# A change to a kernel

A Trainium2 kernel in Tile. Each change is traced through the code before it is run; then its result is given, and at the end why.

## The inputs

From the reference program:

~~~python
D_MODEL = 1024
BATCH = 1
SEQ = 128
DEPTH = 2
DEC_BATCH = 1
DEC_SEQ = 512
PAST_LEN = 128
GRID_W = 64
HEAD_DIM = 64
N_Q_HEADS = 8
N_KV_HEADS = 2
Q_PER_KV = N_Q_HEADS // N_KV_HEADS
ATTN_W = N_Q_HEADS * HEAD_DIM
KV_W = N_KV_HEADS * HEAD_DIM
POOL_W = D_MODEL // 4
POOL_GROUPS = 4
POOL_GW = POOL_W // POOL_GROUPS
POOL_WINDOWS = (2, 4, 8, 16)
CONV_W = D_MODEL // 4
CONV_K = 3
N_BRANCH = 3
FFN_HIDDEN = -(-8 * D_MODEL // (3 * 256)) * 256
Q_BLOCK = 128
ROPE_THETA = 10000.0
ROPE_FREQS = HEAD_DIM // 4
EPS = 1e-6
OFF_CB = POOL_W
OFF_CC = OFF_CB + CONV_W
OFF_CH = OFF_CC + CONV_W
OFF_Q = OFF_CH + CONV_W
OFF_K = OFF_Q + ATTN_W
OFF_V = OFF_K + KV_W
OFF_G = OFF_V + KV_W
IN_W = OFF_G + N_BRANCH * D_MODEL
kernel_name = "hybrid_diffusion_pool_conv_gqa_step"
_drawn_inputs = setup_inputs
def setup_inputs(seed: int = 0) -> dict:
    key = jax.random.key(seed)
    ks = jax.random.split(key, 32)
    f = jnp.float32
    n = lambda i, shape, s: jax.random.normal(ks[i], shape, f) * s
    D = D_MODEL
    return {
        'x_prompt': n(0, (BATCH, SEQ, D), 1.0),
        'x_sample': n(1, (DEC_BATCH, DEC_SEQ, D), 1.0),
        'cache_k': n(2, (DEC_BATCH, DEPTH, PAST_LEN, N_KV_HEADS, HEAD_DIM), 1.0),
        'cache_v': n(3, (DEC_BATCH, DEPTH, PAST_LEN, N_KV_HEADS, HEAD_DIM), 1.0),
        'c': n(4, (DEC_BATCH, D), 1.0),
        'c_ctx': n(5, (D,), 1.0),
        'norm1_g': 1.0 + n(6, (DEPTH, D), 0.02),
        'norm2_g': 1.0 + n(7, (DEPTH, D), 0.02),
        'w_ada': n(8, (DEPTH, D, 6 * D), 0.5 * D ** -0.5),
        'b_ada': n(9, (DEPTH, 6 * D), 0.02),
        'w_in': n(10, (DEPTH, D, IN_W), D ** -0.5),
        'w_pool': n(11, (DEPTH, POOL_GROUPS, POOL_GW, POOL_GW), POOL_GW ** -0.5),
        'pool_scale': 1.0 + n(12, (DEPTH, POOL_W), 0.02),
        'conv_w': n(13, (DEPTH, CONV_K, CONV_W), CONV_K ** -0.5),
        'q_norm_g': 1.0 + n(14, (DEPTH, HEAD_DIM), 0.02),
        'k_norm_g': 1.0 + n(15, (DEPTH, HEAD_DIM), 0.02),
        'w_br_pool': n(16, (DEPTH, POOL_W, D), POOL_W ** -0.5),
        'w_br_conv': n(17, (DEPTH, CONV_W, D), CONV_W ** -0.5),
        'w_br_attn': n(18, (DEPTH, ATTN_W, D), ATTN_W ** -0.5),
        'w_o': n(19, (DEPTH, D, D), D ** -0.5),
        'w_gate': n(20, (DEPTH, D, FFN_HIDDEN), D ** -0.5),
        'w_up': n(21, (DEPTH, D, FFN_HIDDEN), D ** -0.5),
        'w_down': n(22, (DEPTH, FFN_HIDDEN, D), FFN_HIDDEN ** -0.5),
        'final_g': 1.0 + n(23, (D,), 0.02),
    }
def setup_inputs(seed=0):
    import zlib
    import numpy as np
    out = dict(_drawn_inputs(seed))
    spreads = {}
    factors = {'cache_k': 8.0,
     'cache_v': 8.0,
     'norm1_g': 2.767,
     'norm2_g': 6.676,
     'pool_scale': 8.0,
     'q_norm_g': 8.0,
     'k_norm_g': 7.632,
     'final_g': 8.309}
    for name, (base, spread) in spreads.items():
        noise = np.random.default_rng([zlib.crc32(name.encode()), seed]).standard_normal(out[name].shape)
        drawn = base * np.exp(spread * noise) if base else spread * noise
        out[name] = __import__('jax').numpy.asarray(drawn.astype(out[name].dtype))
    for name, factor in factors.items():
        out[name] = (out[name] * factor).astype(out[name].dtype)
    return out
~~~

## The kernel

This version passes the check below. Parts that the changes do not touch are left out, as marked.

~~~python
from contextlib import ExitStack
import numpy as np
import concourse.bass as bass
import concourse.tile as tile
from concourse import mybir
from concourse._compat import with_exitstack
F32 = mybir.dt.float32
F32R = mybir.dt.float32r
AF = mybir.ActivationFunctionType
ALU = mybir.AluOpType
AX = mybir.AxisListType
PSUM = bass.MemoryType.PSUM
DRAM = bass.MemoryType.DRAM
P = 128
D = 1024
KC = D // P
DEPTH = 2
LAT = 512
CTX = 128
TOK = LAT + CTX
HA = 384
HALF = ((0, HA), (HA, TOK - HA))
PAST = 128
NH = 8
# ... lines 25 to 28 left out
GROUPS = ((0, 8), (8, 8), (16, 6))
# ... lines 30 to 32 left out
NADA = 6 * D // P
B_K, B_V, B_Q, B_POOL, B_CC, B_CH, B_CB, B_G = 0, 1, 2, 6, 8, 10, 12, 14
V_N1, V_N2, V_ADA, V_PS, V_CW, V_QG, V_KG = 0, 8, 16, 64, 66, 72, 73
NVEC = 74
PADP = 8
POOLW = PADP + LAT + 2 * PADP + CTX + PADP
# ... lines 39 to 44 left out
WHOLE = ((0, LAT, 0), (LAT, CTX, 1))
# ... lines 46 to 52 left out
class _Pace:
# ... lines 54 to 57 left out
    def spawn(self, gen, delay=0.0):
        k = _Task(gen)
        k.due = self.t + delay
        self.tasks.append(k)
        return k
# ... lines 63 to 79 left out
    def need(self, k, n=None):
        while not k.done and (n is None or k.progress < n):
            self.step(k)
# ... lines 83 to 86 left out
def tile_backbone(ctx: ExitStack, tc: tile.TileContext, a: dict):
    nc = tc.nc
    const = ctx.enter_context(tc.tile_pool(name="const", bufs=1))
    big = ctx.enter_context(tc.tile_pool(name="big", bufs=12))
    att_p = ctx.enter_context(tc.tile_pool(name="att_p", bufs=1))
    wr_p = ctx.enter_context(tc.tile_pool(name="wr_p", bufs=2))
    wh_p = ctx.enter_context(tc.tile_pool(name="wh_p", bufs=3))
    wl_p = ctx.enter_context(tc.tile_pool(name="wl_p", bufs=3))
    tmp = ctx.enter_context(tc.tile_pool(name="tmp", bufs=3))
    two = ctx.enter_context(tc.tile_pool(name="two", bufs=2))
# ... lines 97 to 101 left out
    def nm(s):
        uid[0] += 1
        return f"{s}_{uid[0]}"
    def bigt(s, dt=F32R):
        return big.tile([P, 4, TOK], dt, tag="g", name=nm(s))
    def tt(s, dt=F32):
        return tmp.tile([P, TOK], dt, tag="t", name=nm(s))
    def t2(s, tag="z"):
        return two.tile([P, TOK], F32, tag=tag, name=nm(s))
    def tp(s, dt=F32):
        return pad.tile([P, POOLW], dt, tag="u", name=nm(s))
    def smt(s, w=16):
        return sml.tile([P, w], F32, tag="s" + str(w), name=nm(s))
    def pst(s):
        return ps_p.tile([P, 1024], F32, tag="ps", name=nm(s))
    def toks(ps, c0=0, n=TOK):
        return ps[:, PO + c0 : PO + c0 + n]
    pace = _Pace()
    COL = 1 / 2.4
    def matmul(out, lhsT, rhs, start, stop, passes=1):
        nc.tensor.matmul(out, lhsT=lhsT, rhs=rhs, start=start, stop=stop)
        pace.spent(passes * max(rhs.shape[-1] if len(rhs.shape) == 2 else rhs.shape[-1] * rhs.shape[-2], 128) * COL)
# ... lines 124 to 137 stand in the diff
    gains = [const.tile([P, 4, KC], F32, name=f"gain{l}") for l in range(DEPTH)]
    junk = const.tile([P, 512], F32, name="junk")
    def vcol(l, i, n=1):
# ... lines 141 to 157 stand in the diff
        nc.sync.dma_start(out=w, in_=a["w_ada"][l, m])
        s = state["s"]
# ... lines 160 to 170 stand in the diff
        sc = (1, 4)[which] * KC
        for v in range(2):
            nc.vector.scalar_tensor_tensor(
                gains[l][:, 2 * which + v, :], mods[l][:, v, sc : sc + KC], 1.0,
                vcol(l, (V_N1, V_N2)[which], KC), op0=ALU.add, op1=ALU.mult,
            )
    background = []
    def run_background(n=1):
# ... lines 179 to 191 stand in the diff
    def mm_chunk(ps, w, act, nk, half, k, stride=P, off=0):
        hi, lo = w
        c0, n = HALF[half]
        ws = slice(off + k * stride, off + k * stride + P)
        for i, (wt, xt) in enumerate(((hi, act[0]), (lo, act[0]), (hi, act[1]))):
            matmul(
                toks(ps, c0, n), wt[:, ws], chunk(xt, k)[:, c0 : c0 + n],
                k == 0 and i == 0, k == nk - 1 and i == 2,
            )
    def mm_half(ps, w, act, nk, half, stride=P, off=0):
        for k in range(nk):
            mm_chunk(ps, w, act, nk, half, k, stride, off)
    def mm(ps, w, act, nk, stride=P, off=0):
        for half in range(2):
            mm_half(ps, w, act, nk, half, stride, off)
    def split(hi, lo, src, scale=None):
        if scale is None:
            nc.scalar.copy(hi, src)
            nc.vector.tensor_sub(lo, src, hi)
# ... lines 211 to 217 stand in the diff
        if k == 0:
            nc.scalar.activation(acc[:, c], xk, AF.Square)
# ... lines 220 to 226 stand in the diff
        nt = n // P
        ps = pst("psn")
        s0 = 800 + 16 * half
        for i in range(nt):
            matmul(ps[:, s0 + i : s0 + i + 1], acc[:, c0 + i * P : c0 + i * P + P], sel[:, 0:1], True, True)
        ms = smt("ms")
        r = smt("r")
        nc.vector.tensor_scalar(ms[:, :nt], ps[:, s0 : s0 + nt], EPS, None, op0=ALU.add)
        nc.gpsimd.tensor_tensor(r[:, :nt], ms[:, :nt], mhalf[:, :nt], op=ALU.pow)
        yield 1500
        for i in range(nt):
            matmul(
# ... lines 239 to 254 stand in the diff
        c0, n = HALF[half]
        for k in range(KC):
            norm_chunk(l, which, x, rt, h, k, c0, n, SEGS[half])
            yield 700
    def new_h():
        return ((bigt("hh"), bigt("hh")), (bigt("hl"), bigt("hl")))
    def add_gated(l, seg, x, m, ps, segs):
        for s0, n, v in segs:
            xs = chunk(x, m)[:, s0 : s0 + n]
            nc.vector.scalar_tensor_tensor(
# ... lines 265 to 271 stand in the diff
        def part(m, half):
            mm_half(ps[m], w[m], act, nk, half)
            add_gated(l, seg, x, m, ps[m], SEGS[half])
            if acc is not None:
                stat_add(acc, x, m, half)
        def start(m):
            w[m] = units(m)
            ps[m] = pst("psx")
        for m in range(KC - late):
            start(m)
            mm(ps[m], w[m], act, nk)
            add_gated(l, seg, x, m, ps[m], WHOLE)
            if acc is not None:
                for half in range(2):
                    stat_add(acc, x, m, half)
            run_background()
# ... lines 288 to 306 stand in the diff
        for half in range(2):
            for grp in ((0, 1), (2,)):
                if half == 0:
                    ps += [pst(tag) for _ in grp]
                for k in range(KC):
                    pace.need(box[half], k + 2)
                    for u in grp:
                        mm_chunk(ps[u], ws[u], box["h"], KC, half, k)
            pace.need(box[half])
# ... lines 316 to 320 left out
        nc.scalar.activation(z, toks(ps), AF.Identity, scale=gain)
# ... lines 322 to 344 left out
    def load_rope():
        for i, n in enumerate(("cos", "sin")):
            state[n] = tp(n)
            nc.sync.dma_start(out=state[n][:, :LAT], in_=a["rope"][i])
    def new_keys(l):
        kk = [
            [att_p.tile([P, PAST + TOK], F32R, tag=f"k{g}{p}", name=nm("kk")) for p in range(2)]
# ... lines 352 to 358 left out
    def keys(l, kk, ps):
        def new(z):
            nc.gpsimd.dma_start(out=a["new_k"][l], in_=z[:, LAT:TOK])
        def fill(z):
            for g in range(NKV):
                r0, r1 = slice(g * HD, g * HD + HD), slice((1 - g) * HD, (1 - g) * HD + HD)
                hi, lo = kk[g]
# ... lines 366 to 377 left out
    def values(l, vv, ps):
# ... lines 379 to 382 left out
        pt = pst("ptv")
# ... lines 384 to 386 left out
        for g in range(NKV):
            split(vv[:, 1:, g, 0:HD], vv[:, 1:, g, HD:], ptv[:, :, g, :])
    def queries(l, q4, j, ps):
        def fill(z):
            for e in range(2):
                q = chunk(q4, 2 * j + e)
                r0, r1 = slice(e * HD, e * HD + HD), slice((1 - e) * HD, (1 - e) * HD + HD)
                nc.scalar.copy(q[r0, :], z[r0, :])
                nc.vector.tensor_sub(q[r1, :], z[r0, :], q[r0, :])
# ... lines 396 to 405 stand in the diff
            for n, kt in enumerate((hi, lo)):
                matmul(
                    ps[:, hh * P : hh * P + P], chunk(q4, hh)[:, LAT:TOK], kt[:, PAST + LAT :], n == 0, n == 1
                )
        nmx = smt("nmxc")
        sm = smt("smc")
# ... lines 412 to 440 stand in the diff
            for n, pq in enumerate((ph, pl)):
                matmul(
# ... lines 443 to 450 stand in the diff
        for e in range(2):
# ... lines 452 to 458 stand in the diff
            ps = pst("pss")
            for c0, n in HALF:
                for j, kt in enumerate(kk[hh // 4]):
                    matmul(toks(ps, c0, n), qs, kt[:, c0 : c0 + n], j == 0, j == 1)
            st = smt("st", 3)
            nc.vector.tensor_reduce(st[:, 0:1], toks(ps), axis=AX.X, op=ALU.max, negate=True)
            pp = t2("pp", "p")
            nc.scalar.activation(pp, toks(ps), AF.Exp, bias=st[:, 0:1], accum_out=st[:, 1:2])
            nc.vector.reciprocal(st[:, 2:3], st[:, 1:2])
# ... lines 468 to 470 left out
        def flip(i, pp):
            hh, qt = divmod(i, 4)
# ... lines 473 to 475 left out
            fh, fl = heads[hh]
            pt = pst("pst")
# ... lines 478 to 480 left out
            split(fh[:, :, qs], fl[:, :, qs], pt[:, :TOK].rearrange("p (t q) -> p t q", t=5))
        avs = {}
        def values_of(hh):
            c, e = divmod(hh, 2)
            fh, fl = heads.pop(hh)
            po = pst("po")
            for t in range(5):
                for n, f in enumerate((fh, fl)):
                    matmul(
# ... lines 490 to 506 stand in the diff
                flip(i - 1, pps.pop(i - 1))
                yield gap
            if i >= 5 and (i - 5) % 4 == 0:
# ... lines 510 to 516 stand in the diff
        nc.gpsimd.memset(u[:, :PL], 0.0)
        nc.gpsimd.memset(u[:, PL + LAT : PC], 0.0)
        nc.gpsimd.memset(u[:, PC + CTX :], 0.0)
        nc.scalar.copy(u[:, PL : PL + LAT], toks(ps, 0, LAT))
        nc.scalar.copy(u[:, PC : PC + CTX], toks(ps, LAT, CTX))
        cur = tp("sa")
        nxt = tp("sb")
        lo, hi = 1, POOLW
        nc.gpsimd.tensor_add(cur[:, lo:hi], u[:, lo:hi], u[:, lo - 1 : hi - 1])
        step = 1
        for r in ((slice(64, 128),) if i == 0 else (slice(0, 128), slice(0, 128), slice(64, 128))):
            lo, hi = lo + step, hi - step
# ... lines 529 to 536 left out
        for o, n in ((PL, LAT), (PC, CTX)):
            for e, c in ((0, o), (1, o + n - PADP)):
                f = edge[:, (2 * i + e) * PADP : (2 * i + e + 1) * PADP]
                nc.gpsimd.tensor_mul(cur[:, c : c + PADP], cur[:, c : c + PADP], f)
        c = slice(PL, PC + CTX)
# ... lines 542 to 555 stand in the diff
            matmul(ps[:, LAT:TOK], wt, ut[:, PC : PC + CTX], n == 0, n == 2)
        o = tt("po")
# ... lines 558 to 569 stand in the diff
        for c in (0, LAT + 1, CONVW - 1):
            nc.gpsimd.memset(t[:, c : c + 1], 0.0)
        for d0, s0, n in ((1, 0, LAT), (LAT + 2, LAT, CTX)):
            nc.vector.tensor_mul(t[:, d0 : d0 + n], cc[:, s0 : s0 + n], toks(pch, s0, n))
        y = tp("yc")
        n = CONVW - 2
        nc.vector.tensor_scalar(y[:, :n], t[:, 1 : 1 + n], vcol(l, V_CW + 2 + i), None, op0=ALU.mult)
        nc.vector.scalar_tensor_tensor(
            y[:, :n], t[:, 0:n], vcol(l, V_CW + i), y[:, :n], op0=ALU.mult, op1=ALU.add
        )
# ... lines 580 to 593 stand in the diff
        )
        for m in range(KC):
            acc = None
            brw = None
            for b in range(3):
# ... lines 599 to 608 stand in the diff
                if acc is None:
                    acc = tz
                else:
                    e = nc.gpsimd if b == 1 else nc.vector
# ... lines 613 to 618 stand in the diff
        def run(half):
            if half == 0:
                box["r"] = tp("rt")
            rt = box["r"]
# ... lines 623 to 690 stand in the diff
                        mm_chunk(ps[u], ws[u], h, KC, half, k - 2)
        return h, ps
    x = acc = None
# ... lines 694 to 730 stand in the diff
            pools.append(pace.spawn(g, next(g)))
        for i in range(2):
# ... lines 733 to 753 stand in the diff
                nc.scalar.activation(tz, toks(pg), AF.Tanh, scale=0.5)
                nc.vector.scalar_tensor_tensor(tz, tz, 1.0, toks(pg), op0=ALU.add, op1=ALU.mult)
            else:
                nc.vector.tensor_mul(tz, tz, toks(pu))
                split(chunk(u[0], j), chunk(u[1], j), tz, scale=0.5)
        acc = tp("acc")
        nbox = {}
        for gi, (g0, gn) in enumerate(GROUPS):
# ... lines 762 to 768 stand in the diff
                tz = tt("tzf")
                if early and j < 2:
                    pg = early[2 * j]
                else:
                    w = wunit(a["w_gate"][l, g0 + j])
                    pg = pst("psg")
                    mm(pg, w, h, KC)
                hidden(j, pg, None, tz)
# ... lines 777 to 783 left out
                hidden(j, pg, pu, tz)
                run_background()
            last = gi == len(GROUPS) - 1
            if last:
                run_background(len(background))
                if l + 1 < DEPTH:
                    ada_gain(l + 1, 0)
                    ada_gain(l + 1, 1)
# ... lines 792 to 801 stand in the diff
            xs = dr_p.tile([P, KC, TOK], F32, name=f"xs{l}")
            for i in range(2):
                nc.gpsimd.dma_start(out=xs[:, 4 * i : 4 * i + 4, :], in_=x[i])
            xsrc = xs
    pace.drain()
def _tables():
    f32 = np.float32
    ident = np.eye(P, dtype=f32)
    sel = np.zeros((P, 6), f32)
# ... lines 811 to 837 left out
def _layout(i):
    i = {k: np.asarray(v) for k, v in i.items()}
    f32 = np.float32
    def colblocks(w, cols=P):
        d, k, n = w.shape
        w = w.reshape(d, k // P, P, n // cols, cols).transpose(0, 3, 2, 1, 4)
        return np.ascontiguousarray(w.reshape(d, n // cols, P, (k // P) * cols))
    o = dict(_tables())
    x = np.concatenate([i["x_sample"][0], i["x_prompt"][0]], axis=0)
# ... lines 847 to 854 stand in the diff
    order = [
        np.arange(off[5], off[6]), np.arange(off[6], off[7]), np.arange(off[4], off[5]),
        np.arange(off[0], off[1]), np.arange(off[2], off[3]), np.arange(off[3], off[4]),
        np.arange(off[1], off[2]), np.arange(off[7], wi.shape[2]),
    ]
    o["w_in"] = colblocks(wi[:, :, np.concatenate(order)])
    wp = np.zeros((DEPTH, 2, P, P), f32)
# ... lines 862 to 877 left out
    vec = np.zeros((P, DEPTH * NVEC + 3 * KC), f32)
    def cols(v):
        return v.reshape(-1, P).T
    for l in range(DEPTH):
        b = l * NVEC
        vec[:, b + V_N1 : b + V_N1 + 8] = cols(i["norm1_g"][l])
        vec[:, b + V_N2 : b + V_N2 + 8] = cols(i["norm2_g"][l])
        vec[:, b + V_ADA : b + V_ADA + NADA] = cols(i["b_ada"][l])
        vec[:, b + V_PS : b + V_PS + 2] = cols(i["pool_scale"][l])
        vec[:, b + V_CW : b + V_CW + 6] = cols(i["conv_w"][l])
        vec[:, b + V_QG] = np.tile(i["q_norm_g"][l], 2)
        vec[:, b + V_KG] = np.tile(i["k_norm_g"][l], 2)
    vec[:, DEPTH * NVEC : DEPTH * NVEC + KC] = cols(i["final_g"])
    vec[:, DEPTH * NVEC + KC :: 2] = cols(i["c"][0])
# ... lines 892 to 898 stand in the diff
    arrays = {f"in_{n}": np.ascontiguousarray(v) for n, v in _layout(inputs).items()}
    nc = _bacc.Bacc("TRN2", target_bir_lowering=False, num_devices=1)
    args = {}
    for n, v in arrays.items():
        args[n[3:]] = nc.dram_tensor(n, v.shape, mybir.dt.from_np(v.dtype), kind="ExternalInput").ap()
    for n, shape in _OUTS.items():
        args[n] = nc.dram_tensor(f"out_{n}", shape, F32, kind="ExternalOutput").ap()
    with tile.TileContext(nc) as tc:
        with tc.manual_schedule(engines={mybir.EngineType.PE}):
# ... lines 908 to 914 stand in the diff
    ]
    return (
        np.ascontiguousarray(y[LAT:])[None], np.ascontiguousarray(y[:LAT])[None], kv[0], kv[1]
    )
~~~

## The check

Each version is built for the chip and then run in the instruction-level simulator with its race detector on. The run must end, and the outputs must be finite and agree with the reference within bounds. A version can fail by a data race, a semaphore race, a deadlock, NaN or inf, wrong values, a read of memory that it has not written, or a refusal by the build. The simulator fills memory that was never written with NaN and refuses most reads of bytes that still belong to an earlier tile. Tile gives a tile its slot at its first write; tiles of one tag take their slots in the order in which the code first writes them, while other ready work may be reordered; a deadlock over slots is found when the kernel is built.

## Change 1, to the kernel above

~~~diff
--- before.py
+++ after.py
@@ -124,14 +124,17 @@
     def transpose(out, in_):
         nc.tensor.transpose(out, in_, ident)
         pace.spent(107.0)
+    vec = const.tile([P, DEPTH * NVEC + 3 * KC], F32, name="vec")
+    nc.sync.dma_start(out=vec, in_=a["vec"])
+    x_in = (bigt("x", F32), bigt("x", F32))
+    for k in range(KC):
+        nc.sync.dma_start(out=x_in[k // 4][:, k % 4, :], in_=a["xT"][:, k, :])
+    sel = const.tile([P, 6], F32, name="sel")
+    nc.sync.dma_start(out=sel, in_=a["sel"])
     ident = const.tile([P, P], F32, name="ident")
     nc.sync.dma_start(out=ident, in_=a["ident"])
-    sel = const.tile([P, 6], F32, name="sel")
-    nc.sync.dma_start(out=sel, in_=a["sel"])
     edge = const.tile([P, 4 * PADP], F32, name="edge")
     nc.sync.dma_start(out=edge, in_=a["edge"])
-    vec = const.tile([P, DEPTH * NVEC + 3 * KC], F32, name="vec")
-    nc.sync.dma_start(out=vec, in_=a["vec"])
     mhalf = const.tile([P, 16], F32, name="mhalf")
     nc.vector.memset(mhalf, -0.5)
     mods = [const.tile([P, 2, NADA], F32, name=f"mod{l}") for l in range(DEPTH)]
@@ -141,17 +144,16 @@
         return vec[:, l * NVEC + i : l * NVEC + i + n]
     state = {}
     def make_s():
-        s = att_p.tile([P, 2, D], F32, tag="v", name=nm("sbc"))
+        s = [[None, None], [None, None]]
         for v in range(2):
-            src = a["cvec"][v : v + 1, :].to_broadcast([P, D])
-            nc.sync.dma_start(out=s[:, v, :], in_=src)
             for q in range(2):
-                cs = slice(q * 512, q * 512 + 512)
+                t = att_p.tile([P, PAST + TOK], F32, tag=f"k{v}{q}", name=nm("sbc"))[:, :512]
+                src = a["cvec"][v : v + 1, q * 512 : q * 512 + 512].to_broadcast([P, 512])
+                nc.sync.dma_start(out=t, in_=src)
                 th = tt("th")
-                nc.scalar.activation(th[:, :512], s[:, v, cs], AF.Tanh, scale=0.5)
-                nc.vector.scalar_tensor_tensor(
-                    s[:, v, cs], th[:, :512], 1.0, s[:, v, cs], op0=ALU.add, op1=ALU.mult
-                )
+                nc.scalar.activation(th[:, :512], t, AF.Tanh, scale=0.5)
+                nc.vector.scalar_tensor_tensor(t, th[:, :512], 1.0, t, op0=ALU.add, op1=ALU.mult)
+                s[v][q] = t
         state["s"] = s
     def ada_block(l, m):
         w = wr_p.tile([P, D], F32, tag="wr", name=nm("wada"))
@@ -160,11 +162,11 @@
         for v in range(2):
             part = smt("pa", 1)
             nc.vector.tensor_tensor_reduce(
-                out=junk, in0=w[:, 0:512], in1=s[:, v, 0:512], scale=0.5,
+                out=junk, in0=w[:, 0:512], in1=s[v][0], scale=0.5,
                 scalar=vcol(l, V_ADA + m), op0=ALU.mult, op1=ALU.add, accum_out=part,
             )
             nc.vector.tensor_tensor_reduce(
-                out=junk, in0=w[:, 512:1024], in1=s[:, v, 512:1024], scale=0.5,
+                out=junk, in0=w[:, 512:1024], in1=s[v][1], scale=0.5,
                 scalar=part, op0=ALU.mult, op1=ALU.add, accum_out=mods[l][:, v, m : m + 1],
             )
     def ada_gain(l, which):
@@ -179,13 +181,13 @@
         for _ in range(n):
             if background:
                 background.pop(0)()
-    def wunit(src, n=D):
+    def wunit(src, n=D, eng=None):
         raw = wr_p.tile([P, D], F32, tag="wr", name=nm("wr"))
         nc.sync.dma_start(out=raw[:, :n], in_=src)
         hi = wh_p.tile([P, D], F32R, tag="wh", name=nm("wh"))
         lo = wl_p.tile([P, D], F32R, tag="wl", name=nm("wl"))
         nc.scalar.copy(hi[:, :n], raw[:, :n])
-        nc.vector.tensor_sub(lo[:, :n], raw[:, :n], hi[:, :n])
+        (eng or nc.vector).tensor_sub(lo[:, :n], raw[:, :n], hi[:, :n])
         return hi, lo
     def chunk(t, k):
         return t[k // 4][:, k % 4, :]
@@ -211,7 +213,7 @@
         else:
             nc.scalar.activation(hi, src, AF.Copy, scale=scale)
             nc.vector.scalar_tensor_tensor(lo, src, scale, hi, op0=ALU.mult, op1=ALU.subtract)
-    def stat_add(acc, x, k, half):
+    def stat_add(acc, x, k, half, l0=False):
         c0, n = HALF[half]
         c = slice(c0, c0 + n)
         xk = chunk(x, k)[:, c]
@@ -220,7 +222,7 @@
         else:
             sq = tt("sq")
             nc.scalar.activation(sq[:, :n], xk, AF.Square)
-            e = nc.vector if k == KC - 1 else nc.gpsimd
+            e = nc.vector if l0 or k >= KC - 3 else nc.gpsimd
             e.tensor_add(acc[:, c], acc[:, c], sq[:, :n])
     def rstd(rt, acc, half):
         c0, n = HALF[half]
@@ -239,16 +241,20 @@
                 toks(ps, c0 + i * P, P), r[:, i : i + 1].to_broadcast([P, P]), ident, True, True, passes=4
             )
         nc.scalar.copy(rt[:, c0 : c0 + n], toks(ps, c0, n))
-    def norm_chunk(l, which, x, r, h, k, c0, n, segs):
+    def norm_chunk(l, which, x, r, h, k, c0, n, segs, share=True):
         sh = (0, 3)[which] * KC
         t = tt("xr")
-        nc.vector.tensor_mul(t[:, :n], chunk(x, k)[:, c0 : c0 + n], r[:, c0 : c0 + n])
+        odd = share and k % 2 == 1
+        e = nc.gpsimd if odd or not share else nc.vector
+        e.tensor_mul(t[:, :n], chunk(x, k)[:, c0 : c0 + n], r[:, c0 : c0 + n])
         for s0, sn, v in segs:
             sl = t[:, s0 - c0 : s0 - c0 + sn]
-            nc.scalar.activation(
-                sl, sl, AF.Identity,
-                bias=mods[l][:, v, sh + k : sh + k + 1], scale=gains[l][:, 2 * which + v, k : k + 1],
-            )
+            scale = gains[l][:, 2 * which + v, k : k + 1]
+            bias = mods[l][:, v, sh + k : sh + k + 1]
+            if odd:
+                nc.vector.tensor_scalar(sl, sl, scale, bias, op0=ALU.mult, op1=ALU.add)
+            else:
+                nc.scalar.activation(sl, sl, AF.Identity, bias=bias, scale=scale)
         split(chunk(h[0], k)[:, c0 : c0 + n], chunk(h[1], k)[:, c0 : c0 + n], t[:, :n])
     def norm_half(l, which, x, rt, acc, h, half):
         yield from rstd(rt, acc, half)
@@ -265,7 +271,7 @@
                 xs, toks(ps, s0, n), mods[l][:, v, seg * KC + m : seg * KC + m + 1], xs,
                 op0=ALU.mult, op1=ALU.add,
             )
-    def residual(l, seg, x, acc, units, act, nk, norm=None):
+    def residual(l, seg, x, acc, units, act, nk, norm=None, ahead=None):
         late = 3 if acc is not None else 0
         ps = {}
         w = {}
@@ -288,19 +294,20 @@
         for m in range(KC - late, KC):
             start(m)
             part(m, 0)
-            run_background()
+        got = ahead() if ahead else None
         if norm:
             norm(0)
         for m in range(KC - late, KC):
             part(m, 1)
         if norm:
             norm(1)
+        return got
     def start_norm(l, which, x, acc, box):
         box["h"] = new_h()
         def go(half):
             if half == 0:
                 box["r"] = tp("rt")
-            box[half] = pace.spawn(norm_half(l, which, x, box["r"], acc, box["h"], half), 1900.0)
+            box[half] = pace.spawn(norm_half(l, which, x, box["r"], acc, box["h"], half), 2300.0)
         return go
     def first_blocks(box, ws, tag):
         ps = []
@@ -396,10 +403,6 @@
         return head_norm(ps, vcol(l, V_QG), 64.0, lambda z: None, fill)
     ROWS = (slice(0, HD), slice(HD, P))
     def attention_ctx(q4, kk, vv, ao):
-        pts = bigt("ptc")
-        flat = pts.rearrange("p a b -> p (a b)")
-        ph = flat[:, 0:1024].rearrange("p (h q) -> p h q", h=NH)
-        pl = flat[:, 1024:2048].rearrange("p (h q) -> p h q", h=NH)
         ps = pst("psc")
         for hh in range(NH):
             hi, lo = kk[hh // 4]
@@ -412,29 +415,25 @@
         nc.vector.tensor_reduce(
             nmx[:, :NH], ps.rearrange("p (h k) -> p h k", h=NH), axis=AX.X, op=ALU.max, negate=True
         )
-        pps = []
-        for b in range(2):
-            pp = t2("ppc", "p")
-            for i in range(4):
-                hh = 4 * b + i
-                nc.scalar.activation(
-                    pp[:, i * P : i * P + P], ps[:, hh * P : hh * P + P], AF.Exp,
-                    bias=nmx[:, hh : hh + 1], accum_out=sm[:, hh : hh + 1],
-                )
-            nc.vector.reciprocal(sm[:, 8 + 4 * b : 12 + 4 * b], sm[:, 4 * b : 4 * b + 4])
-            for i in range(4):
-                hh = 4 * b + i
-                nc.vector.tensor_scalar(
-                    pp[:, i * P : i * P + P], pp[:, i * P : i * P + P], sm[:, 8 + hh : 9 + hh], None,
-                    op0=ALU.mult,
-                )
-            pps.append(pp)
+        pp = wh_p.tile([P, D], F32, tag="wh", name=nm("ppc"))
+        for hh in range(NH):
+            c = slice(hh * P, hh * P + P)
+            nc.scalar.activation(
+                pp[:, c], ps[:, c], AF.Exp, bias=nmx[:, hh : hh + 1], accum_out=sm[:, hh : hh + 1]
+            )
+        nc.vector.reciprocal(sm[:, 8:16], sm[:, 0:8])
+        for hh in range(NH):
+            c = slice(hh * P, hh * P + P)
+            nc.vector.tensor_scalar(pp[:, c], pp[:, c], sm[:, 8 + hh : 9 + hh], None, op0=ALU.mult)
         yield 5000
         pt = pst("ptc")
         for hh in range(NH):
-            i = hh % 4
-            transpose(pt[:, hh * P : hh * P + P], pps[hh // 4][:, i * P : i * P + P])
-        split(flat[:, 0:1024], flat[:, 1024:2048], pt)
+            transpose(pt[:, hh * P : hh * P + P], pp[:, hh * P : hh * P + P])
+        fh = wh_p.tile([P, D], F32R, tag="wh", name=nm("ptch"))
+        fl = wl_p.tile([P, D], F32R, tag="wl", name=nm("ptcl"))
+        ph = fh.rearrange("p (h q) -> p h q", h=NH)
+        pl = fl.rearrange("p (h q) -> p h q", h=NH)
+        split(fh, fl, pt)
         yield 2600
         po = pst("poc")
         for g in range(NKV):
@@ -443,8 +442,8 @@
                     po[:, g * 512 : g * 512 + 512], vv[:, 5, g, :], pq[:, 4 * g : 4 * g + 4, :],
                     n == 0, n == 1,
                 )
-        sec = tp("secc")
-        av = t2("avc")
+        sec = tt("secc")
+        av = t2("avc", "p")
         s3 = sec[:, :512].rearrange("p (c q) -> p c q", c=4)
         o4 = po.rearrange("p (c e q) -> p c e q", c=4, e=2)
         a3 = av[:, :512].rearrange("p (c q) -> p c q", c=4)
@@ -452,7 +451,7 @@
             nc.scalar.copy(s3[ROWS[0]], o4[ROWS[1], :, e, :])
             nc.vector.tensor_add(a3[ROWS[e]], o4[ROWS[0], :, e, :], s3[ROWS[0]])
         split(ao[0][:, :, LAT:TOK], ao[1][:, :, LAT:TOK], a3)
-    def attention(q4, kk, vv, ao, gap):
+    def attention(q4, kk, vv, ao, gap, ready):
         def scores(i):
             hh, qt = divmod(i, 4)
             qs = chunk(q4, hh)[:, qt * P : qt * P + P]
@@ -490,17 +489,22 @@
                         po[:, :LAT], vv[:, t, hh // 4, :], f[:, t, :], t == 0 and n == 0, t == 4 and n == 1
                     )
             if e == 0:
-                avs[c] = t2("av")
+                avs[c] = att_p.tile([P, LAT], F32, tag="av", name=nm("av"))
             av = avs[c]
-            sec = t2("sec")
+            sec = tt("sec")
             nc.scalar.copy(sec[ROWS[0], :LAT], po[ROWS[1], :LAT])
             nc.vector.tensor_add(av[ROWS[e], :LAT], po[ROWS[0], :LAT], sec[ROWS[0], :LAT])
             if e == 1:
-                split(ao[0][:, c, :LAT], ao[1][:, c, :LAT], av[:, :LAT])
+                split(ao[0][:, c, :LAT], ao[1][:, c, :LAT], av)
         n = 4 * NH
         pps = {}
         for i in range(n + 2):
             if i < n:
+                if i % 8 == 0:
+                    while len(ready) <= 2 + i // 8:
+                        yield gap
+                    for t in ready[: 3 + i // 8]:
+                        pace.need(t)
                 pps[i] = scores(i)
                 yield gap
             if 0 <= i - 1 < n:
@@ -510,7 +514,7 @@
                 values_of((i - 5) // 4)
                 yield gap
     def pool(l, h, i, pc):
-        w = wunit(a["w_in"][l, B_POOL + i])
+        w = wunit(a["w_in"][l, B_POOL + i], eng=nc.gpsimd)
         ps = pst("psu")
         mm(ps, w, h, KC)
         u = tp("u")
@@ -542,14 +546,15 @@
         nc.vector.scalar_tensor_tensor(
             u[:, c], cur[:, c], sel[:, 4 + i : 5 + i], u[:, c], op0=ALU.mult, op1=ALU.subtract
         )
+        uh = tp("uh", dt=F32R)
+        ul = tp("ul", dt=F32R)
+        split(uh[:, c], ul[:, c], u[:, c])
+        yield 9500
         w = tt("wp")
         nc.sync.dma_start(out=w[:, :P], in_=a["w_pool"][l, i])
         wh = tt("wph", dt=F32R)
         split(wh[:, 0:P], wh[:, P : 2 * P], w[:, :P])
-        uh = tp("uh", dt=F32R)
-        ul = tp("ul", dt=F32R)
-        split(uh[:, c], ul[:, c], u[:, c])
-        yield 13000
+        yield 3500
         ps = pst("psp")
         for n, (wt, ut) in enumerate(((wh[:, 0:P], uh), (wh[:, P : 2 * P], uh), (wh[:, 0:P], ul))):
             matmul(ps[:, :LAT], wt, ut[:, PL : PL + LAT], n == 0, n == 2)
@@ -558,12 +563,12 @@
         nc.scalar.activation(o, ps[:, :TOK], AF.Identity, scale=vcol(l, V_PS + i))
         split(pc[0][:, i, :], pc[1][:, i, :], o)
     def conv(l, h, i, pc):
-        w = wunit(a["w_in"][l, B_CC + i])
+        w = wunit(a["w_in"][l, B_CC + i], eng=nc.gpsimd)
         pcc = pst("pscc")
         mm(pcc, w, h, KC)
         cc = tp("cc")
         nc.scalar.copy(cc[:, :TOK], toks(pcc))
-        w = wunit(a["w_in"][l, B_CH + i])
+        w = wunit(a["w_in"][l, B_CH + i], eng=nc.gpsimd)
         pch = pst("psch")
         mm(pch, w, h, KC)
         t = tp("tc")
@@ -580,14 +585,14 @@
         nc.vector.scalar_tensor_tensor(
             y[:, :n], t[:, 2 : 2 + n], vcol(l, V_CW + 4 + i), y[:, :n], op0=ALU.mult, op1=ALU.add
         )
-        w = wunit(a["w_in"][l, B_CB + i])
+        w = wunit(a["w_in"][l, B_CB + i], eng=nc.gpsimd)
         pcb = pst("pscb")
         mm(pcb, w, h, KC)
         o = tt("oc")
         for d0, s0, n in ((0, 0, LAT), (LAT + 1, LAT, CTX)):
             nc.vector.tensor_mul(o[:, s0 : s0 + n], y[:, d0 : d0 + n], toks(pcb, s0, n))
         split(pc[0][:, 2 + i, :], pc[1][:, 2 + i, :], o)
-    def merge(l, h, pc, ao):
+    def merge(l, h, pc, ao, attended):
         mg = ((bigt("mh"), bigt("mh")), (bigt("ml"), bigt("ml")))
         parts = (
             tuple([t[:, 0:2, :]] for t in pc), tuple([t[:, 2:4, :]] for t in pc), tuple([t] for t in ao)
@@ -599,10 +604,12 @@
                 w = wunit(a["w_in"][l, B_G + b * KC + m])
                 psz = pst("psz")
                 mm(psz, w, h, KC)
-                tz = tt("tz")
+                tz = tt("tz") if b else t2("tz0")
                 nc.scalar.activation(tz, toks(psz), AF.Tanh, scale=0.5)
                 if brw is None:
                     brw = wunit(a["w_br"][l, m])
+                if m == 0 and b == 2:
+                    attended()
                 psb = pst("psb")
                 mm(psb, brw, parts[b], (2, 2, 4)[b], off=2 * b * P)
                 nc.vector.scalar_tensor_tensor(tz, tz, 1.0, toks(psb), op0=ALU.add, op1=ALU.mult)
@@ -613,6 +620,7 @@
                     e.tensor_add(acc, acc, tz)
                 run_background()
             split(chunk(mg[0], m), chunk(mg[1], m), acc, scale=0.5)
+            run_background()
         return mg
     def final_norm(x, acc):
         box = {}
@@ -623,68 +631,68 @@
             yield from rstd(rt, acc, half)
             c0, n = HALF[half]
             for k in range(KC):
-                y = tt("y")
+                xk = chunk(x, k)[:, c0 : c0 + n]
                 nc.vector.scalar_tensor_tensor(
-                    y[:, :n], chunk(x, k)[:, c0 : c0 + n], vec[:, DEPTH * NVEC + k : DEPTH * NVEC + k + 1],
-                    rt[:, c0 : c0 + n], op0=ALU.mult, op1=ALU.mult,
+                    xk, xk, vec[:, DEPTH * NVEC + k : DEPTH * NVEC + k + 1], rt[:, c0 : c0 + n],
+                    op0=ALU.mult, op1=ALU.mult,
                 )
-                nc.sync.dma_start(out=a["yT"][k, :, c0 : c0 + n], in_=y[:, :n])
-        return lambda half: pace.spawn(run(half), 1900.0)
+                if k % 2:
+                    nc.sync.dma_start(
+                        out=a["yT"][:, k - 1 : k + 1, c0 : c0 + n],
+                        in_=x[k // 4][:, k % 4 - 1 : k % 4 + 1, c0 : c0 + n],
+                    )
+                yield 700
+        return lambda half: pace.spawn(run(half), 2300.0)
     def begin():
         ct = vec[:, DEPTH * NVEC + KC : DEPTH * NVEC + 3 * KC]
         st = const.tile([P, 2 * KC], F32, name="st")
         nc.scalar.activation(st, ct, AF.Tanh, scale=0.5)
         nc.vector.scalar_tensor_tensor(st, st, 1.0, ct, op0=ALU.add, op1=ALU.mult)
-        x = (bigt("x", F32), bigt("x", F32))
+        x = x_in
+        make_s()
         acc = tp("acc")
         for k in range(KC):
-            nc.sync.dma_start(out=chunk(x, k), in_=a["xT"][:, k, :])
-        ws = [wunit(a["w_in"][0, b]) for b in (B_K, B_V)]
-        for k in range(KC):
             for half in range(2):
-                stat_add(acc, x, k, half)
+                stat_add(acc, x, k, half, True)
         rt = tp("rt")
         for half in range(2):
             for _ in rstd(rt, acc, half):
                 pass
-        ps = [pst("psf") for _ in ws]
+        ws = []
         h = new_h()
         rows = {}
         def ada(k):
-            w = bigt("wa", F32)
-            for i in range(2):
-                src = a["w_ada0"][k].rearrange("p (a b) -> p a b", a=4)
-                nc.sync.dma_start(out=w[:, 2 * i : 2 * i + 2, 0:512], in_=src[:, 2 * i : 2 * i + 2])
+            w = bigt("wa", F32).rearrange("p a b -> p (a b)")
+            nc.sync.dma_start(out=w[:, :D], in_=a["w_ada0"][k])
+            ada_block(0, k)
             row = pst("row")
-            for i in range(2):
-                for kc in range(KC):
-                    matmul(
-                        row[0:2, i * P : i * P + P], st[:, 2 * kc : 2 * kc + 2],
-                        w[:, 2 * i + kc // 4, (kc % 4) * P : (kc % 4) * P + P], kc == 0, kc == KC - 1, passes=4,
-                    )
+            for kc in range(KC):
+                matmul(
+                    row[0:2, :P], st[:, 2 * kc : 2 * kc + 2], w[:, kc * P : kc * P + P],
+                    kc == 0, kc == KC - 1, passes=4,
+                )
             rows[k] = tt("rows")
-            nc.vector.tensor_copy(rows[k][0:2, : 2 * P], row[0:2, 0 : 2 * P])
+            nc.scalar.copy(rows[k][0:2, :P], row[0:2, :P])
         def ada_cols(k):
             pa = pst("pa")
-            for i in range(2):
-                matmul(
-                    pa[:, 2 * i : 2 * i + 2], rows[k][0:2, i * P : i * P + P], ident[0:2, 0:2], True, True
-                )
-            for i in range(2):
-                m = i * KC + k
-                nc.vector.tensor_scalar(
-                    mods[0][:, :, m], pa[:, 2 * i : 2 * i + 2], 0.5, vcol(0, V_ADA + m),
-                    op0=ALU.mult, op1=ALU.add,
-                )
+            matmul(pa[:, 0:2], rows[k][0:2, :P], ident[0:2, 0:2], True, True)
+            m = KC + k
             nc.vector.tensor_scalar(
-                gains[0][:, 0:2, k], mods[0][:, :, KC + k], 1.0, vcol(0, V_N1 + k), op0=ALU.add, op1=ALU.mult
-            )
-            norm_chunk(0, 0, x, rt, h, k, 0, TOK, WHOLE)
+                mods[0][:, :, m], pa[:, 0:2], 0.5, vcol(0, V_ADA + m), op0=ALU.mult, op1=ALU.add
+            )
+            nc.vector.tensor_scalar(
+                gains[0][:, 0:2, k], mods[0][:, :, m], 1.0, vcol(0, V_N1 + k), op0=ALU.add, op1=ALU.mult
+            )
+            norm_chunk(0, 0, x, rt, h, k, 0, TOK, WHOLE, share=False)
         for k in range(KC + 2):
             if k < KC:
                 ada(k)
+            if k < 2:
+                ws.append(wunit(a["w_in"][0, (B_K, B_V)[k]]))
             if 0 <= k - 1 < KC:
                 ada_cols(k - 1)
+            if k == 1:
+                ps = [pst("psf") for _ in range(2)]
             if k >= 2:
                 for u in range(2):
                     for half in range(2):
@@ -694,37 +702,37 @@
     xsrc = a["xT"]
     box = {}
     for l in range(DEPTH):
-        load_rope()
         if l == 0:
             h, ps = begin()
             ps.append(None)
+            load_rope()
             kk, vv = new_keys(l), new_values(l)
         else:
+            load_rope()
             kk, vv = new_keys(l), new_values(l)
-            ws = [wunit(a["w_in"][l, b]) for b in (B_K, B_V, B_Q)]
             ps = first_blocks(box, ws, "psf")
             h = box["h"]
         q4 = (bigt("q4"), bigt("q4"))
         ready = [pace.spawn(keys(l, kk, ps[0])), pace.spawn(values(l, vv, ps[1]))]
+        ao = (bigt("aoh"), bigt("aol"))
+        pc = (bigt("pch"), bigt("pcl"))
+        def attend():
+            yield from attention(q4, kk, vv, ao, 950, ready)
+        def attend_ctx():
+            for t in ready:
+                pace.need(t)
+            yield from attention_ctx(q4, kk, vv, ao)
         for j in range(4):
             if j or ps[2] is None:
-                w = wunit(a["w_in"][l, B_Q + j])
+                w = wunit(a["w_in"][l, B_Q + j], eng=nc.gpsimd if j else None)
                 psq = pst("psq")
                 mm(psq, w, h, KC)
             else:
                 psq = ps[2]
             ready.append(pace.spawn(queries(l, q4, j, psq)))
-        ao = (bigt("aoh"), bigt("aol"))
-        pc = (bigt("pch"), bigt("pcl"))
-        def attend():
-            for t in ready[:3]:
-                pace.need(t)
-            yield 0
-            for t in ready[3:]:
-                pace.need(t)
-            yield from attention(q4, kk, vv, ao, 800)
-            yield from attention_ctx(q4, kk, vv, ao)
-        att = pace.spawn(attend(), 6000.0)
+            if j == 0:
+                att = pace.spawn(attend(), 5000.0)
+        ctx_att = pace.spawn(attend_ctx(), 8000.0)
         pools = []
         for i in range(2):
             g = pool(l, h, i, pc)
@@ -733,21 +741,25 @@
             conv(l, h, i, pc)
         for t in pools:
             pace.need(t)
-        pace.need(att)
-        if l == 0:
-            make_s()
-            background += [lambda m=m: ada_block(0, m) for m in range(2 * KC, NADA)]
-            background += [lambda m=m: ada_block(1, m) for m in range(NADA)]
-        mg = merge(l, h, pc, ao)
+        def attended():
+            for t in (att, ctx_att):
+                pace.need(t)
+            if l == 0 and not background:
+                make_s()
+                background.extend(lambda m=m: ada_block(0, m) for m in range(2 * KC, NADA))
+                background.extend(lambda m=m: ada_block(1, m) for m in range(NADA))
+        mg = merge(l, h, pc, ao, attended)
         x = (bigt("x", F32), bigt("x", F32))
         for i in range(2):
             nc.sync.dma_start(out=x[i], in_=xsrc[:, 4 * i : 4 * i + 4, :])
         if l == 0:
+            run_background(len(background) - NADA)
             ada_gain(0, 1)
         acc = tp("acc")
         box = {}
-        residual(
-            l, 2, x, acc, lambda m: wunit(a["w_o"][l, m]), mg, KC, start_norm(l, 1, x, acc, box)
+        ws = residual(
+            l, 2, x, acc, lambda m: wunit(a["w_o"][l, m]), mg, KC, start_norm(l, 1, x, acc, box),
+            lambda: [wunit(a[n][l, j]) for n, j in (("w_gate", 0), ("w_up", 0), ("w_gate", 1))],
         )
         def hidden(j, pg, pu, tz):
             if pu is None:
@@ -762,7 +774,6 @@
             u = ((bigt("uh"), bigt("uh")), (bigt("ul"), bigt("ul")))
             early = None
             if gi == 0:
-                ws = [wunit(a["w_gate"][l, 0]), wunit(a["w_up"][l, 0]), wunit(a["w_gate"][l, 1])]
                 early = first_blocks(box, ws, "psf")
                 h = box["h"]
             for j in range(gn):
@@ -792,10 +803,13 @@
                     go = start_norm(l + 1, 0, x, acc, nbox)
                 else:
                     go = final_norm(x, acc)
-            residual(
+            ahead = None
+            if last and l + 1 < DEPTH:
+                ahead = lambda: [wunit(a["w_in"][l + 1, b]) for b in (B_K, B_V, B_Q)]
+            ws = residual(
                 l, 5, x, acc if last else None,
                 lambda m: wunit(a["w_down8"][l, gi, m] if gn == 8 else a["w_down6"][l, m], gn * P),
-                u, gn, go if last else None,
+                u, gn, go if last else None, ahead,
             )
         box = nbox
         if l + 1 < DEPTH:
@@ -847,8 +861,7 @@
     o["xT"] = np.ascontiguousarray(x.T.reshape(KC, P, TOK).transpose(1, 0, 2))
     o["cvec"] = np.ascontiguousarray(np.stack([i["c"][0], i["c_ctx"]]))
     o["w_ada"] = np.ascontiguousarray(i["w_ada"].transpose(0, 2, 1).reshape(DEPTH, NADA, P, D))
-    wa = i["w_ada"][0, :, : 2 * D].reshape(KC, P, 2, KC, P)
-    o["w_ada0"] = np.ascontiguousarray(wa.transpose(3, 1, 2, 0, 4).reshape(KC, P, 2 * D))
+    o["w_ada0"] = colblocks(i["w_ada"][:1, :, D : 2 * D])[0]
     wi = i["w_in"]
     p4 = D // 4
     off = np.cumsum([0, p4, p4, p4, p4, NH * HD, NKV * HD, NKV * HD])
@@ -892,7 +905,7 @@
     vec[:, DEPTH * NVEC + KC + 1 :: 2] = cols(i["c_ctx"])
     o["vec"] = vec
     return o
-_OUTS = {"yT": (KC, P, TOK), "new_k": (DEPTH, P, CTX), "new_v": (DEPTH, P, CTX)}
+_OUTS = {"yT": (P, KC, TOK), "new_k": (DEPTH, P, CTX), "new_v": (DEPTH, P, CTX)}
 def kernel(**inputs):
     import concourse.bacc as _bacc
     from concourse.bass_utils import run_bass_kernel_spmd as _run
@@ -908,7 +921,7 @@
             tile_backbone(tc, args)
     r = _run(nc, [arrays], core_ids=[0])
     got = {n: np.asarray(r.results[0][f"out_{n}"]) for n in _OUTS}
-    y = got["yT"].reshape(D, TOK).T
+    y = got["yT"].transpose(1, 0, 2).reshape(D, TOK).T
     kv = [
         np.ascontiguousarray(got[n].reshape(DEPTH, NKV, HD, CTX).transpose(0, 3, 1, 2))[None]
         for n in ("new_k", "new_v")
~~~

### Trace

1. Hunks in order.
 - Constants: `vec`, `x_in`, `sel`, `ident`, `edge` load in a new order; `x_in` takes two `big` tiles.
 - `make_s`: four `[P, 768]` tiles of `att_p`, tags `k00`..`k11`, each viewed as `[:, :512]`; `ada_block` reads `s[v][q]`.
 - `wunit` gains `eng`; `stat_add` and `norm_chunk` redistribute engines.
 - `residual` gains `ahead`, loses a `run_background()`; delays 1900 become 2300.
 - `attention_ctx`: `pp`, `fh` in tag `wh`, `fl` in `wl`, `secc` in `t`, `avc` in `p`.
 - `attention`: `ready` gating, `av` in `att_p`, `sec` in `t`.
 - `pool`: the w_pool load moves past a yield; `conv` uses GpSimd.
 - `merge`: first `tz` in tag `z`, `attended()` at m=0, b=2, an extra background call.
 - `final_norm`: in place, paired stores, new `yT` shape.
 - `begin`: shift columns through `ada_block`, scale columns through matmul; the host layout changes.
 - Main loop: rope load, task spawning, `ahead` lambdas.

2. Early `make_s` against the keys. Could `s` share a slot with live keys? In `begin`, `ada_block(0, k)` for k=0..7 reads `s`; `new_keys(0)` comes after `begin()`. The second `make_s()` follows `pace.need(t)` for `att` and `ctx_att`, so every matmul on `kk` precedes it. `new_keys(1)` follows `run_background(len(background))`, the last reader of `s`. The view is fully loaded over 512 columns and nothing reads 512..767. Tags and sizes match, 3072 bytes each.

3. Values of the early modulation. `ada_block(0, k)` fills m=0..7 and `ada_cols` fills m=8..15 (`m = KC + k`). `colblocks(w_ada[:1, :, D:2D])[0]` has shape (8, 128, 1024), with column kc*128+c, and the matmul reads `w[:, kc*P : kc*P+P]` with `st[:, 2kc : 2kc+2]`. `bigt` flattened has 2560 columns, so `:D` fits. The row is copied to 128 columns and multiplied by `ident[0:2, 0:2]`, giving `pa[:, 0:2]`. The 0.5 factor appears in both paths. Both halves of the modulation are written before `norm_chunk`.

4. Loop order in `begin`. k=0: `ada(0)`, K weights. k=1: `ada(1)`, V weights, `ada_cols(0)`, then `ps`. k=2: `ada(2)`, `ada_cols(1)`, chunk 0 of both units. k=9: chunk 7, written at k=8. `ws` has two entries before k=2. Live tag `t`: `rows[k]` plus `xr`, within three.

5. Background counts. The list is 32+48=80. Merge runs it at m=0 after b=2 and after the split (2), then 7*4=28, so 30 are gone and 50 remain. `run_background(len(background) - NADA)` runs 2, ending layer 0 before `ada_gain(0, 1)` and the gates of segment 2. The last group flushes the rest before `ada_gain(l + 1, ...)`. The removed call in the late loop therefore loses nothing.

6. `ahead` against `wh` (3 slots). The late loop holds three weights until `part(m, 1)`, and `ahead()` asks for three more before that. Is there a cycle? The first new copy waits for the matmuls of `part(5, 1)`. TensorE order is fixed: parts 5, 6, 7 of half 1, with norm steps among them. Those norm steps need `psn`, `t` and `rt`, none of which comes from the new weights. The blocked scalar and vector writes do not hold ready work, as other work may be reordered. `wr` has two slots: raw 3 waits for raw 1, itself released once weight 5 goes. No background call claims `wr` in between. Each wait points at earlier PE work.

7. Use of the returned `ws`. `residual(l, 2, ...)` returns gate 0, up 0, gate 1, and the gi=0 `first_blocks` reads them before the next assignment. At gi=2 of layer 0 it returns K, V, Q, read at l=1. The names are bound in time.

8. `wh` in `attention_ctx`. `pp` lives over a yield of 5000. Concurrent main work holds one unit in pool and conv, or `brw` plus `w` in merge: three in all. `fh` is written after the last transpose of `pp`, so the count stays three. `wl`: `w`, `brw`, `fl`, three.

9. `avc` in tag `p` (2 slots). `attention` yields between `scores(i)` and `flip(i - 1)` with both `pp` live, and `ctx_att` may then ask for a third. Its write waits for the transposes of `flip(i - 1)`. Does that flip depend on `avc`? While waiting, `poc` keeps one PSUM tile and `secc` one slot of `t`. The flip needs one PSUM tile and `fh`/`fl` of heads; main holds one or two. The buffer count of `ps_p` is left out; each tile is two banks, so at most four fit. With four, `poc`, main's one and the flip's `pt` fit, `pss(i)` being freed by its exp, whose `p` slot came earlier. In `t`, `secc` leaves two for main's `tz` or `oc`. The cycle does not form.

10. Ordering in `attention`. At i=0 three entries of `ready` are needed; at i=8, head 2 needs queries 1, index 3, within `ready[: 4]`; at i=24, `ready[: 6]` covers queries 3. At spawn `ready` has length 3. `attend_ctx` is spawned after all four queries and needs all. `av` at bufs=1: its split at e=1 precedes the next c's allocation.

11. `big` (12 slots) in merge. h 4, q4 2, ao 2, pc 2 make 10 while attention still runs, and the `fh`/`fl` of a head take the other two. `mg` is named early, but its first write is the split after b=2 of m=0, past `attended()`; then q4 is free and 8+4=12. `ao` is read only with b=2, after `attended()`. In `z`, `tz0` is one per m, released by the split.

12. Pool and space. `uh`, `ul` are still written before the yield, and `wp`, `wph` before the matmuls. In `att_p`, the 8192-byte `sbc` leaves tag `v`; `values` indexes `vv` as six blocks of two 128-wide groups, 6144 bytes, so 2048 are saved and `av` adds 2048. No growth.

13. Engine legality. GpSimd now does `tensor_sub` on raw and hi, and `tensor_mul` on x and `rt`, all SBUF. `tensor_scalar` takes two fp32 `[P, 1]` pointers, the same-dtype pair that the Trainium skill's VectorE page on scalar operands asks for. The `rows` copy from PSUM is on ScalarE, which may read it.

14. `final_norm`. `xk` is overwritten in place per half; `part(m, 1)` touches columns 384..639 only, while half 0 rewrites 0..383. `rstd` reads `acc`, not x. k=1 stores slices 0:2, k=3 stores 2:4, k=5 and 7 the same of x[1]. The host transposes (P, KC, TOK) to (KC, P, TOK), giving row k*128+p. It matches.

15. Weighing. No printed line gives a fault. The riskiest new access is `avc` in tag `p` beside two live score tiles; it closes because `flip(i - 1)` needs nothing that `avc` holds. Next is `ahead()` over full `wh`, closed by the PE order of `part(m, 1)`. The residual doubt is a slot deadlock involving the unseen `pad` and `ps_p` counts. The forecast is a pass.

Verdict before the run: it passes the check (chance of passing: 80 in 100).

### Result

The version passed the check.

## Why change 1 passed

A near version deadlocked:

~~~text
DeadlockException: Deadlock detected!
Tile sbc_432_2557 (needed by I-2558, InstDMACopy from kernel.py::150) is waiting for a slot of tag 'v' of pool 'att_p' (bufs=1); all of that tag's slots are held by v2_114_581.
Tile wr_309_1698 (needed by I-1699, InstDMACopy from kernel.py::187) is waiting for a slot of tag 'wr' of pool 'wr_p' (bufs=2); all of that tag's slots are held by wr_252_1375, wr_288_1566.
Tile pp_238_1282 (needed by I-1283, InstActivation from kernel.py::474) is waiting for a slot of tag 'p' of pool 'two' (bufs=2); all of that tag's slots are held by ppc_234_1254, ppc_235_1264.
[cut]
~~~

From that version to this one (the hunks that bear on the fault; 5 others are left out):

~~~diff
--- before.py
+++ after.py
@@ -145,15 +145,14 @@
     state = {}
     def make_s():
-        s = att_p.tile([P, 2, D], F32, tag="v", name=nm("sbc"))
+        s = [[None, None], [None, None]]
         for v in range(2):
-            src = a["cvec"][v : v + 1, :].to_broadcast([P, D])
-            nc.sync.dma_start(out=s[:, v, :], in_=src)
             for q in range(2):
-                cs = slice(q * 512, q * 512 + 512)
+                t = att_p.tile([P, PAST + TOK], F32, tag=f"k{v}{q}", name=nm("sbc"))[:, :512]
+                src = a["cvec"][v : v + 1, q * 512 : q * 512 + 512].to_broadcast([P, 512])
+                nc.sync.dma_start(out=t, in_=src)
                 th = tt("th")
-                nc.scalar.activation(th[:, :512], s[:, v, cs], AF.Tanh, scale=0.5)
-                nc.vector.scalar_tensor_tensor(
-                    s[:, v, cs], th[:, :512], 1.0, s[:, v, cs], op0=ALU.add, op1=ALU.mult
-                )
+                nc.scalar.activation(th[:, :512], t, AF.Tanh, scale=0.5)
+                nc.vector.scalar_tensor_tensor(t, th[:, :512], 1.0, t, op0=ALU.add, op1=ALU.mult)
+                s[v][q] = t
         state["s"] = s
     def ada_block(l, m):
@@ -405,8 +404,4 @@
     ROWS = (slice(0, HD), slice(HD, P))
     def attention_ctx(q4, kk, vv, ao):
-        fh = wh_p.tile([P, D], F32R, tag="wh", name=nm("ptch"))
-        fl = wl_p.tile([P, D], F32R, tag="wl", name=nm("ptcl"))
-        ph = fh.rearrange("p (h q) -> p h q", h=NH)
-        pl = fl.rearrange("p (h q) -> p h q", h=NH)
         ps = pst("psc")
         for hh in range(NH):
@@ -421,26 +416,22 @@
             nmx[:, :NH], ps.rearrange("p (h k) -> p h k", h=NH), axis=AX.X, op=ALU.max, negate=True
         )
-        pps = []
-        for b in range(2):
-            pp = t2("ppc", "p")
-            for i in range(4):
-                hh = 4 * b + i
-                nc.scalar.activation(
-                    pp[:, i * P : i * P + P], ps[:, hh * P : hh * P + P], AF.Exp,
-                    bias=nmx[:, hh : hh + 1], accum_out=sm[:, hh : hh + 1],
-                )
-            nc.vector.reciprocal(sm[:, 8 + 4 * b : 12 + 4 * b], sm[:, 4 * b : 4 * b + 4])
-            for i in range(4):
-                hh = 4 * b + i
-                nc.vector.tensor_scalar(
-                    pp[:, i * P : i * P + P], pp[:, i * P : i * P + P], sm[:, 8 + hh : 9 + hh], None,
-                    op0=ALU.mult,
-                )
-            pps.append(pp)
+        pp = wh_p.tile([P, D], F32, tag="wh", name=nm("ppc"))
+        for hh in range(NH):
+            c = slice(hh * P, hh * P + P)
+            nc.scalar.activation(
+                pp[:, c], ps[:, c], AF.Exp, bias=nmx[:, hh : hh + 1], accum_out=sm[:, hh : hh + 1]
+            )
+        nc.vector.reciprocal(sm[:, 8:16], sm[:, 0:8])
+        for hh in range(NH):
+            c = slice(hh * P, hh * P + P)
+            nc.vector.tensor_scalar(pp[:, c], pp[:, c], sm[:, 8 + hh : 9 + hh], None, op0=ALU.mult)
         yield 5000
         pt = pst("ptc")
         for hh in range(NH):
-            i = hh % 4
-            transpose(pt[:, hh * P : hh * P + P], pps[hh // 4][:, i * P : i * P + P])
+            transpose(pt[:, hh * P : hh * P + P], pp[:, hh * P : hh * P + P])
+        fh = wh_p.tile([P, D], F32R, tag="wh", name=nm("ptch"))
+        fl = wl_p.tile([P, D], F32R, tag="wl", name=nm("ptcl"))
+        ph = fh.rearrange("p (h q) -> p h q", h=NH)
+        pl = fl.rearrange("p (h q) -> p h q", h=NH)
         split(fh, fl, pt)
         yield 2600
@@ -452,6 +443,6 @@
                     n == 0, n == 1,
                 )
-        sec = tp("secc")
-        av = t2("avc")
+        sec = tt("secc")
+        av = t2("avc", "p")
         s3 = sec[:, :512].rearrange("p (c q) -> p c q", c=4)
         o4 = po.rearrange("p (c e q) -> p c e q", c=4, e=2)
@@ -499,11 +490,11 @@
                     )
             if e == 0:
-                avs[c] = t2("av")
+                avs[c] = att_p.tile([P, LAT], F32, tag="av", name=nm("av"))
             av = avs[c]
-            sec = t2("sec")
+            sec = tt("sec")
             nc.scalar.copy(sec[ROWS[0], :LAT], po[ROWS[1], :LAT])
             nc.vector.tensor_add(av[ROWS[e], :LAT], po[ROWS[0], :LAT], sec[ROWS[0], :LAT])
             if e == 1:
-                split(ao[0][:, c, :LAT], ao[1][:, c, :LAT], av[:, :LAT])
+                split(ao[0][:, c, :LAT], ao[1][:, c, :LAT], av)
         n = 4 * NH
         pps = {}
~~~

The riskiest place is the score tiles of tag `p` (pool `two`, bufs=2), which two tasks, `att` and `ctx_att`, now share. In the near version `attention_ctx` made two `ppc` tiles with `t2("ppc", "p")`, kept both in `pps` across `yield 5000`, and read them last in the later transposes. The message shows `pp_238` waiting for tag `p`, whose two slots are held by `ppc_234` and `ppc_235`.

That version also named `fh` and `fl` at the top of `attention_ctx`. The message is cut, so which edge closed the cycle is only likely: the context transposes stand behind other TensorE work in a fixed order, and that work needs `pp` or a later tile.

In this version the line `pp = wh_p.tile([P, D], F32, tag="wh", name=nm("ppc"))` takes one `wh` slot and none of `p`. The one remaining context use of `p`, `av = t2("avc", "p")`, is written after the last context matmul and is released by `split(ao[0][:, :, LAT:TOK], ...)`, with no yield between.

The message also shows `sbc` waiting for tag `v`, held by `v2`. `make_s` now uses tags `k00` to `k11`. The rule, that a slot must be released by work that does not wait for its next user, comes from the message and the code.

On a chip. No chip run of this version is shown, and a pass in the simulator leaves that open.

The trace in hindsight. The forecast was right. Steps 8 and 9 decided it.

Step 5 holds. `run_background()` also stands after b=0 and b=1, but at m=0 the list is still empty there, because `attended()` fills it at b=2. So m=0 runs two blocks, each later m runs four, and 2+7*4=30 is right.

Step 4 is incomplete: "Live tag `t`: `rows[k]` plus `xr`, within three" leaves out `rows[k - 1]`, which is live until `ada_cols(k - 1)` has read it; with it the count is three, which still fits. `th` and `sq` belong to the code before that loop.

Step 9 assumes "each tile is two banks, so at most four fit", which is right, but takes four as the count, a left-out line. Its claim that in `t` `secc` leaves two slots for main's `tz` or `oc` is not safe: `pool` holds `wph`, also of tag `t`, across `yield 3500`, and the step does not count it. Step 12 rests on the left-out shape of `new_values`, step 8 on a guess about concurrent work.

The pass settles the doubt about `pad`, `ps_p` and `wh` slots.

To carry over. When a task that yields shares a pool tag with another task, count the slots it holds across each yield, and check that the TensorE work releasing them does not stand behind work that needs more slots of the same tag than are left.
